# A change to a kernel

A Trainium2 kernel in Tile. Each change is traced through the code before it is run; then its result is given, and at the end why.

## The inputs

From the reference program:

~~~python
D_MODEL = 1024
BATCH = 1
SEQ = 256
DEPTH = 1
N_META = 16
CHUNK = 128
Q_BLOCK = 128
PAD = CHUNK - N_META
D_SSD = 2 * D_MODEL
SSD_HEAD_DIM = 64
H_SSD = D_SSD // SSD_HEAD_DIM
SSD_GROUPS = 4
D_STATE = 128
CONV_K = 4
CONV_DIM = D_SSD + 2 * SSD_GROUPS * D_STATE
H_ATT = 16
ATT_HEAD_DIM = 64
D_ATT = H_ATT * ATT_HEAD_DIM
N_COLS = D_SSD + CONV_DIM + H_SSD + D_ATT + 3 * D_ATT + H_ATT + 2 * D_MODEL
EPS = 1e-6
DEPTH_2 = 2
CONV_CH = 512
N_HEADS = 8
HEAD_DIM = 64
ATTN_CH = N_HEADS * HEAD_DIM
D_MIX = CONV_CH + ATTN_CH
D_IN = 2 * CONV_CH + 3 * ATTN_CH
CONV_K_2 = 31
GRID_W = 64
WIN_R = 8
WIN_C = 16
Q_CB = 16
N_CB = GRID_W // Q_CB
BAND_C = Q_CB + WIN_C
D_FF = 2816
N_EXPERTS = 8
TOP_K = 2
D_FF_EXPERT = 3584
MOE_BLK = 128
N_DENSE = (DEPTH_2 + 1) // 2
N_MOE = DEPTH_2 // 2
D_PLE = 256
LN_EPS = 1e-5
DEEPNORM_ALPHA = (2.0 * DEPTH_2) ** 0.25
DEEPNORM_BETA = (8.0 * DEPTH_2) ** -0.25
_drawn_inputs = setup_inputs
def setup_inputs(seed=0):
    out = dict(first_inputs(seed))
    for name, value in second_inputs(seed + 1).items():
        if name != "x":
            out[name + "_2"] = value
    return out
def setup_inputs(seed=0):
    import zlib
    import numpy as np
    out = dict(_drawn_inputs(seed))
    spreads = {}
    factors = {'b_in_2': 5.729,
     'conv_b_2': 5.953,
     'conv_ln_g_2': 7.331,
     'conv_ln_b_2': 14.11,
     'rpb_2': 64.0,
     'ple_gate_b_2': 25.535,
     'b_out_2': 3.403}
    for name, (base, spread) in spreads.items():
        noise = np.random.default_rng([zlib.crc32(name.encode()), seed]).standard_normal(out[name].shape)
        drawn = base * np.exp(spread * noise) if base else spread * noise
        out[name] = __import__('jax').numpy.asarray(drawn.astype(out[name].dtype))
    for name, factor in factors.items():
        out[name] = (out[name] * factor).astype(out[name].dtype)
    return out
~~~

## The kernel

This version passes the check below. Parts that the changes do not touch are left out, as marked.

~~~python
from contextlib import ExitStack
import numpy as np
import concourse.bass as bass
import concourse.tile as tile
from concourse import mybir
F32 = mybir.dt.float32
F32R = mybir.dt.float32r
BF16 = mybir.dt.bfloat16
I32 = mybir.dt.int32
AF = mybir.ActivationFunctionType
OP = mybir.AluOpType
AX = mybir.AxisListType
PSUM = bass.MemoryType.PSUM
P = 128
D = 1024
NT = 2
KD = 8
META = 16
TALL = META + NT * P
UNIT = 2048
HALVES = 2
RAW3 = 3
CKB = 1
NEG = -1e30
EPS = 1e-6
LN_EPS = 1e-5
ALPHA = 4.0 ** 0.25
FF = 2816
KF = FF // P
NE = 8
FE = 3584
NJ = FE // 512
def _kt(w):
    k, n = w.shape
    return w.reshape(k // P, P, n).transpose(1, 0, 2)
def _flat(a):
    return np.ascontiguousarray(a).reshape(P, -1)
def _cols(w):
    return [_flat(_kt(w[:, c:c + 256])) for c in range(0, w.shape[1], 256)]
def _rows(w, width):
    n = UNIT // width
    out = []
    for c in range(0, w.shape[1], width):
        t = _kt(w[:, c:c + width])
        out += [_flat(t[:, k:k + n]) for k in range(0, t.shape[1], n)]
    return out
O_Z, O_XS, O_B, O_C, O_DT, O_ZA, O_Q, O_K, O_V, O_F, O_G = (
# ... lines 48 to 53 left out
    def xbc(g):
        return (_cols(np.concatenate([w_in[:, O_B + P * g:O_B + P * (g + 1)],
                                      w_in[:, O_C + P * g:O_C + P * (g + 1)]], 1))
                + _cols(w_in[:, O_XS + 512 * g:O_XS + 512 * (g + 1)]))
# ... lines 58 to 69 left out
def _stream_mix(w, wo, pw, pg):
    u = _rows(pw, D)
    for c in range(0, 512, 256):
        u += _cols(w[:, c:c + 256]) + _cols(w[:, 512 + c:768 + c])
    for c in range(0, 512, 256):
        u += _cols(w[:, 1024 + c:1280 + c]) + _cols(w[:, 1536 + c:1792 + c])
    u += _rows(w[:, 2048:], 512)
    o = _rows(wo, 512)
    u += [o[1], o[3], o[0], o[2]]
    u += _rows(pg, 512)
    return u
def _stream_ffn(w1, w3, w2):
    u = []
    for c in range(0, FF, 256):
        u += _cols(w1[:, c:c + 256]) + _cols(w3[:, c:c + 256])
    t = np.concatenate([_kt(w2[:, :512]), _kt(w2[:, 512:])], 1)
    return u + [_flat(t[:, k:k + 4]) for k in range(0, 2 * KF, 4)]
def _stream_moe(w1, w3, w2):
    out = np.empty((NE, 6 * NJ, P, UNIT), np.float32)
    for e in range(NE):
        for j in range(NJ):
            c = slice(512 * j, 512 * j + 512)
            out[e, 6 * j:6 * j + 6] = (_rows(w1[e][:, c], 512) + _rows(w3[e][:, c], 512)
                                       + _rows(w2[e][c], 512))
    return out
def _consts():
    i = np.arange(P)
    ident = np.eye(P)
    tri = (i[:, None] <= i[None, :]) * 1.0
    stri = (i[:, None] < i[None, :]) * 1.0
    caus = np.where(i[None, :] > i[:, None], NEG, 0.0)
    sgn = np.where(i < 32, 1.0, -1.0)[:, None]
    iota = np.tile(i[None, :], (P, 1))
    e = np.arange(8)
    less = np.tile(((e[None, :] < e[:, None]) * 1.0).reshape(1, 64), (P, 1))
    return np.concatenate([ident, tri, stri, caus, sgn, iota, less], 1).astype(np.float32)
_, C_TRI, C_STRI, C_CAUS, C_SGN, C_IOTA, C_LESS = 0, 128, 256, 384, 512, 513, 641
N_CONST = 705
def _rpb_index():
    t = np.arange(256)
    r, c = t // 64, t % 64
    dr = r[None, :] - r[:, None] + 7
    dc = np.clip(c[None, :] - c[:, None] + 15, 0, 30)
    lo = np.clip(c - 8, 0, 48)[:, None]
    outside = (c[None, :] < lo) | (c[None, :] >= lo + 16)
    return dr, np.where(outside, 31, dc)
def _per_part(v):
    return np.ascontiguousarray(v.reshape(-1, P).T)
def _host(i):
# ... lines 119 to 137 left out
    for l in range(2):
        a["ws2"] += _stream_mix(g["w_in_2"][l], g["w_out_2"][l], g["ple_w_2"][l], g["ple_gate_w_2"][l])
        if l == 0:
            a["ws2"] += _stream_ffn(g["ffn_w1_2"][0], g["ffn_w3_2"][0], g["ffn_w2_2"][0])
        a["cols2"].append(np.concatenate(
            [_per_part(g["b_in_2"][l])] + [_per_part(g["conv_w_2"][l][t]) for t in range(31)]
            + [_per_part(g[n][l]) for n in ("conv_b_2", "conv_ln_g_2", "conv_ln_b_2")], 1))
        a["rows2"].append(np.stack([g[n][l] for n in ("b_out_2", "ln1_g_2", "ln1_b_2", "ple_gate_b_2",
                                                     "ln2_g_2", "ln2_b_2")]))
        t = np.pad(g["rpb_2"][l], ((0, 0), (0, 0), (0, 1)), constant_values=NEG)[:, dr, dc].reshape(4, 2, NT, P, NT * P)
        a["rpb"].append(t.transpose(0, 3, 1, 2, 4).reshape(4, P, 1024))
        a["pT"].append(_kt(np.ascontiguousarray(g["p_2"][l, 0].T)))
    a["ws2"], a["cols2"], a["rows2"], a["rpb"], a["pT"] = (
        np.stack(a[n]) for n in ("ws2", "cols2", "rows2", "rpb", "pT"))
# ... lines 152 to 155 left out
R_PRE, R_SSD, R_POST, R_AL = 0, 1024, 3072, 4096
def _steps(order):
    return [(e, order[:i].count(e)) for i, e in enumerate(order)]
def _moe_order(steps):
    out = []
    for i in range(len(steps) + 1):
        if i < len(steps):
            out += [(steps[i][0], 6 * steps[i][1] + t) for t in range(4)]
        if i:
            out += [(steps[i - 1][0], 6 * steps[i - 1][1] + t) for t in (4, 5)]
    return out
STEPS = _steps((0, 0, 0, 4, 0, 4, 0, 4, 0, 4, 0, 4, 4, 4) + (1, 5, 6, 7) * NJ + (2,) * NJ + (3,) * NJ)
WIDE = (1, 2, 3)
FIXED = [e for e, _ in _moe_order(STEPS)].index(4)
class Unit:
    def __init__(self, raw, parts, width):
        self.raw = raw.rearrange("p (k c) -> p k c", c=width)
        self.parts = [[t.rearrange("p (k c) -> p k c", c=width) for t in p] for p in parts]
        self.n = UNIT // width
    def __call__(self, k, c=slice(None)):
        i, k = divmod(k, self.n // len(self.parts))
        return [t[:, k, c] for t in self.parts[i]]
class Kern:
    def __init__(self, tc, ctx, A, nring=(3, 3)):
        self.tc, self.nc, self.A, self.ctx = tc, tc.nc, A, ctx
        nc = self.nc
        self.dram = ctx.enter_context(tc.tile_pool(name="dram", bufs=1, space=bass.MemoryType.DRAM))
        self.const = ctx.enter_context(tc.tile_pool(name="const", bufs=1))
        self.rawp = ctx.enter_context(tc.tile_pool(name="rawp", bufs=nring[0]))
        self.splp = ctx.enter_context(tc.tile_pool(name="splp", bufs=HALVES * nring[1]))
        self.small = ctx.enter_context(tc.tile_pool(name="small", bufs=2))
        self.ps = ctx.enter_context(tc.tile_pool(name="ps", bufs=1, space=PSUM))
        self.hold = ctx.enter_context(ExitStack())
        self.x1 = self.hold.enter_context(tc.tile_pool(name="hold", bufs=1, side="right")).tile([P, NT, D], F32, name="ha")
        self.raws, self.spls = [self.rawp] * nring[0], [self.splp] * (HALVES * nring[1])
        self.ahead, self.ready = 2, []
        self.srcs = [(A["ws"][i],) for i in range(A["ws"].shape[0])]
        self.srcs += [(A["ws2"][i],) for i in range(A["ws2"].shape[0])]
        if "wm" in A:
            self.srcs += [(A["wm"][0, u], e in WIDE) for e, u in _moe_order(STEPS)[:FIXED]]
    def load_ident(self):
        self.cst = self.const.tile([P, N_CONST], F32, name="cst")
        self.nc.scalar.dma_start(self.cst[:, :P], self.A["consts"][:, :P])
        self.ident = self.cst[:, :P]
    def load_consts(self):
# ... lines 201 to 205 left out
        self.ones = self.const.tile([P, P], F32, name="ones")
        nc.gpsimd.memset(self.ones, 1.0)
        self.identb = self.const.tile([P, P], BF16, name="identb")
        nc.vector.tensor_copy(self.identb, self.ident)
        self.nidentb = self.const.tile([P, P], BF16, name="nidentb")
        nc.vector.tensor_scalar(self.nidentb, self.ident, -1.0, None, op0=OP.mult)
        self.causb = self.const.tile([P, P], BF16, name="causb")
# ... lines 213 to 215 left out
    def bank(self, shape, name):
        return self.ps.tile(shape, F32, name=name, bufs=2 if name == "tp" else 3)
    def prepare(self, src, split=True):
        nc = self.nc
        raw = self.next_of(self.raws).tile([P, UNIT], F32, name="raw")
        nc.sync.dma_start(raw, src)
        out, w = [], UNIT // HALVES
        for i in range(HALVES if split else 0):
            splp = self.next_of(self.spls)
            hi = splp.tile([P, w], F32R, name="whi")
            lo = splp.tile([P, w], F32R, name="wlo")
            x = raw[:, w * i:w * i + w]
            nc.scalar.copy(hi, x)
            nc.vector.tensor_sub(lo, x, hi.bitcast(F32))
            out.append((hi, lo))
        return raw, out
    def next_of(self, pools):
        pools.append(pools.pop(0))
        return pools[-1]
    def rows_unit(self, width):
        while self.srcs and len(self.ready) <= self.ahead:
            self.ready.append(self.prepare(*self.srcs.pop(0)))
        return Unit(*self.ready.pop(0), width)
    def cols_unit(self):
        return self.rows_unit(256)
    def mm3(self, out, lhi, llo, rhi, rlo, start, stop):
        nc = self.nc
        nc.tensor.matmul(out, lhi, rhi, start=start, stop=False)
        nc.tensor.matmul(out, lhi, rlo, start=False, stop=False)
        nc.tensor.matmul(out, llo, rhi, start=False, stop=stop)
    def f_out(self, out, w, c, x, t0, t1):
        n = w.n
        for k in range(n):
            self.mm3(out, *w(k, slice(c, c + P)),
                     x[0][:, k, t0:t1], x[1][:, k, t0:t1], k == 0, k == n - 1)
    def t_out(self, outs, w, k0, x, t0, kall):
        n = w.n
        for tb in range(NT):
            for k in range(n):
                kk = k0 + k
                s = slice(t0 + tb * P, t0 + (tb + 1) * P)
                self.mm3(outs[tb], x[0][:, kk, s], x[1][:, kk, s], *w(k),
                         kk == 0, kk == kall - 1)
    def t_jobs(self, jobs, x, t0=0):
        for tb in range(NT):
            s = slice(t0 + tb * P, t0 + (tb + 1) * P)
            for outs, w, ks in jobs:
                for k, kk, start, stop in ks:
                    self.mm3(outs[tb], x[0][:, kk, s], x[1][:, kk, s], *w(k), start, stop)
    def split(self, hi, lo, src):
        self.nc.scalar.copy(hi, src)
        self.nc.vector.tensor_sub(lo, src, hi.bitcast(F32))
    def rstd(self, v, n=P):
        nc = self.nc
        y, t, p = (self.small.tile([P, 2], F32, name="rs_" + c)[:n, :v.shape[1]] for c in "ytp")
        nc.vector.tensor_scalar(y.bitcast(I32), v.bitcast(I32), -0.5, 1597463007.0,
                                op0=OP.mult, op1=OP.add)
        def vyy():
            if v.shape[1] == 1:
                nc.vector.scalar_tensor_tensor(t, y, v, y, op0=OP.mult, op1=OP.mult)
            else:
                nc.vector.tensor_mul(t, y, v)
                nc.vector.tensor_mul(t, t, y)
# ... lines 279 to 286 left out
    def row(self, pool, src, off, n, name, bufs=None, eng=None):
        t = pool.tile([P, n], F32, name=name, bufs=bufs)
        ap = bass.AP(tensor=src.tensor, offset=src.offset + off, ap=[[0, P], [1, n]])
        (eng or self.nc.scalar).dma_start(t, ap)
        return t
    def all_rows(self, src, r0, n, c0, width):
        w = src.shape[1]
        return bass.AP(tensor=src.tensor, offset=src.offset + r0 * w + c0, ap=[[0, P], [w, n], [1, width]])
    def rms_scale(self, x, n, width, scr, eps):
        nc = self.nc
        ss = self.small.tile([P, 1], F32, name="ss")[:n]
        nc.scalar.activation(scr, x, AF.Square, accum_out=ss)
        v = self.small.tile([P, 1], F32, name="ssv")[:n]
        nc.vector.tensor_scalar(v, ss, 1.0 / width, eps, op0=OP.mult, op1=OP.add)
        return self.rstd(v, n)
    def first_block(self):
        tc, nc, A = self.tc, self.nc, self.A
        with ExitStack() as ctx:
            ph = ctx.enter_context(tc.tile_pool(name="b1", bufs=1))
            u = (ph.tile([P, KD, TALL], F32R, name="uhi"), ph.tile([P, KD, TALL], F32R, name="ulo"))
            self.cols1 = ph.tile([P, 137], F32, name="cols1")
            with tc.tile_pool(name="dts", bufs=1, side="right") as rp:
                wdf = rp.tile([P, KD * 48], F32, name="wdf")
                al = rp.tile([P, 64], F32, name="al")
# ... lines 311 to 314 left out
            with tc.tile_pool(name="ssd", bufs=1, side="right") as sp:
                af = self.x1.rearrange("p a b -> p (a b)").rearrange("p (k t) -> p k t", t=NT * P)
                with tc.tile_pool(name="att", bufs=1) as ap:
# ... lines 318 to 322 left out
                yp = ctx.enter_context(tc.tile_pool(name="yT", bufs=1))
                y = (yp.tile([P, 16, NT * P], F32R, name="yhi"), yp.tile([P, 16, NT * P], F32R, name="ylo"))
                p1 = yp.tile([P, KD, NT * P], F32, name="p1")
                self.hgb = yp.tile([P, 16], F32, name="hgb")
# ... lines 327 to 334 left out
            self.rowp = self.hold.enter_context(tc.tile_pool(name="rows", bufs=1, side="right"))
            self.hctx = self.ctx.enter_context(ExitStack())
            self.hp = self.hctx.enter_context(tc.tile_pool(name="hT", bufs=1, side="right"))
            self.ple_load(0)
            with tc.tile_pool(name="mrg", bufs=1, side="right") as mp:
                return self.b1_merge(mp, yp, u, y, af, p1)
    def b1_gate(self, j, half, u, dst):
        w = self.cols_unit()
        for e in range(2):
            m = 8 * half + 2 * j + e
            acc = self.bank([P, NT * P], "acc")
            self.f_out(acc, w, e * P, u, META, TALL)
            self.nc.scalar.activation(dst[e], acc, AF.Tanh, scale=0.5, bias=self.hgb[:, m:m + 1])
    def b1_norm(self, u, others):
        tc, nc, A = self.tc, self.nc, self.A
        with tc.tile_pool(name="nrm", bufs=1, side="right") as pool:
            xs = []
            self.load_ident()
            xm = pool.tile([META, D], F32, name="xm")
            for tb in range(NT):
                x = pool.tile([P, D], F32, name=f"x{tb}")
# ... lines 356 to 363 left out
            for x, n, c0 in xs:
                xn = pool.tile([P, D], F32, name="xn", bufs=3)[:n]
# ... lines 366 to 374 left out
    def b1_dt(self, sc, rp, u, raw, al):
        tc, nc, A = self.tc, self.nc, self.A
        N = 48
        dsk = sc.tile([P, 32], F32, name="dsk")
        nc.vector.tensor_scalar(dsk, al[:, 32:], 0.5, None, op0=OP.mult)
        abc = rp.tile([P, 32], F32, name="abc")
        nc.scalar.activation(abc, al[:, 0:32], AF.Exp)
        nc.vector.tensor_scalar(abc, abc, -1.0, None, op0=OP.mult)
        with tc.tile_pool(name="dt", bufs=1, side="right") as pool:
            hi = pool.tile([P, KD, N], F32R, name="wdfh")
            lo = pool.tile([P, KD, N], F32R, name="wdfl")
# ... lines 386 to 389 left out
            sb = pool.tile([N, 1], F32, name="sb")
            nc.vector.tensor_mul(sb, self.cols1[:N, 0:1], self.sgn[:N])
            t = {n: pool.tile([N, TALL], F32, name="dt_" + n) for n in ("x", "e", "z", "q", "p")}
# ... lines 393 to 407 left out
            spt = rp.tile([P, 3, N], F32, name="spt")
# ... lines 409 to 413 left out
        adt = rp.tile([P, 3, 32], F32, name="adt")
# ... lines 415 to 431 left out
        acs = rp.tile([P, 3, 32], F32, name="acs")
        tot = rp.tile([P, 2, 32], F32, name="tot")
        nck = rp.tile([P, 3, 16], F32, name="nck")
# ... lines 435 to 439 left out
        dd = sc.tile([P, 2, 32], F32, name="dd")
# ... lines 441 to 446 left out
        cdec = sc.tile([P, 32], F32, name="cdec")
        nc.scalar.activation(cdec, tot[:, 1], AF.Exp)
        ea = sc.tile([P, 2, 32], F32, name="ea")
        nc.scalar.activation(ea, acs[:, 1:], AF.Exp)
        nc.vector.tensor_scalar(ea, ea, 0.5, None, op0=OP.mult)
        dth = sc.tile([P, 2, 32], F32, name="dth")
        nc.vector.tensor_scalar(dth, spt[:, 1:, :32], 0.125, None, op0=OP.mult)
        nacs = sc.tile([P, 2, 32], F32, name="nacs")
        nc.vector.tensor_scalar(nacs, acs[:, 1:], -1.0, None, op0=OP.mult)
        self.s = dict(nacs=nacs, dd=dd, cdec=cdec, ea=ea, dth=dth, dsk=dsk)
        nckn = rp.tile([P, 3, 16], F32, name="nckn")
        nc.vector.tensor_scalar(nckn[:M, 0], nck[:M, 0], -1.0, None, op0=OP.mult)
        nc.vector.tensor_scalar(nckn[:, 1:], nck[:, 1:], -1.0, None, op0=OP.mult)
        self.future = sc.tile([P, P], F32, name="future")
        nc.vector.tensor_scalar(self.future, tri, -NEG, NEG, op0=OP.mult, op1=OP.add)
        self.racs = self.dram.tile([32, NT * P], F32, name="racs")
        self.rnck = self.dram.tile([16, TALL], F32, name="rnck")
        for src, dst, n, ck in ((nckn, self.rnck, 16, cks),
# ... lines 465 to 468 left out
            t = rp.tile([32, TALL], F32, name="rows", bufs=2)[:n, :ck[-1][1]]
            nc.vector.tensor_copy(t, tp[:n, :ck[-1][1]])
            nc.scalar.dma_start(dst, t)
    def conv_tile(self, sp, ps, m, out):
        nc, c = self.nc, self.cols1
        w = [c[:, 25 + 24 * t + m:26 + 24 * t + m] for t in range(4)]
        acc = sp.tile([P, TALL], F32, name="cacc", bufs=2)
        nc.scalar.activation(acc, ps, AF.Identity, bias=c[:, 1 + m:2 + m], scale=w[3])
        for d in (1, 2, 3):
            nc.vector.scalar_tensor_tensor(acc[:, d:], ps[:, :TALL - d], w[3 - d], acc[:, d:],
                                           op0=OP.mult, op1=OP.add)
        th = sp.tile([P, TALL], F32, name="cth", bufs=1)
        nc.scalar.activation(th, acc, AF.Tanh, scale=0.5)
        nc.vector.scalar_tensor_tensor(out, th, 1.0, acc, op0=OP.add, op1=OP.mult)
    def b1_xbc(self, sp, g, u):
        nc = self.nc
        cks = ((0, META), (META, META + P), (META + P, TALL))
        bc = sp.tile([P, 2, TALL], F32, name="bc", bufs=2)
# ... lines 487 to 491 left out
        bt = sp.tile([P, 2, P], F32, name="bt", bufs=2)
# ... lines 493 to 498 left out
        for j in range(4):
# ... lines 500 to 503 left out
            x = sp.tile([P, TALL], F32, name="xf", bufs=4)
            self.conv_tile(sp, acc, 4 * g + j, x)
            xf.append(x)
        xt = sp.tile([P, 3, 512], F32, name="xt", bufs=2)
# ... lines 508 to 514 left out
    def b1_z(self, sp, g, u):
        nc = self.nc
        zw = sp.tile([P, NT, 512], F32, name="zw", bufs=2)
        zp = [self.bank([P, 512], "acc") for _ in range(NT)]
        for k0 in (0, 4):
            w = self.rows_unit(512)
            self.t_out(zp, w, k0, u, META, KD)
        for tb in range(NT):
            nc.scalar.activation(zw[:, tb], zp[tb], AF.Tanh, scale=0.5)
            nc.vector.scalar_tensor_tensor(zw[:, tb], zw[:, tb], 1.0, zp[tb], op0=OP.add, op1=OP.mult)
        return zw
    def b1_ssd(self, sp, g, parts, zw, y):
# ... lines 527 to 531 left out
        def hb(t, n=P):
            return t[:n, hs][:, :, None].to_broadcast([n, 8, 64])
        def v8(t):
            return t.rearrange("p (h d) -> p h d", d=64)
        xw = sp.tile([P, 512], F32, name="xw", bufs=1)
        h = [sp.tile([P, 512], F32, name=f"h{c}") for c in range(2)]
# ... lines 538 to 541 left out
        xw = sp.tile([P, 512], F32, name="xw", bufs=1)
# ... lines 543 to 547 left out
        for c in (1, 2):
# ... lines 549 to 551 left out
            seg = sp.tile([P, 8, P], F32, name="seg", bufs=3)
# ... lines 553 to 557 left out
            xd = sp.tile([P, 512], F32, name="xd", bufs=2)
# ... lines 559 to 565 left out
            yt = sp.tile([P, 512], F32, name="yt", bufs=2)
            t1 = sp.tile([P, 512], F32, name="xw", bufs=1)
            t2 = sp.tile([P, 512], F32, name="xw", bufs=1)
# ... lines 569 to 580 left out
    def b1_qkv(self, ap, g, u):
        nc = self.nc
        cks = ((0, META), (META, META + P), (META + P, TALL))
        q = ap.tile([P, 2, 2, NT * P], F32, name="q", bufs=2)
        nc.gpsimd.memset(q[64:, :, 0], 0.0)
        nc.gpsimd.memset(q[:64, :, 1], 0.0)
        k = ap.tile([P, 2, TALL], F32, name="k", bufs=2)
        v = ap.tile([P, 2, TALL], F32, name="v", bufs=1)
        vt = ap.tile([P, 3, 256], F32, name="vt", bufs=2)
        z = ap.tile([P, 2, NT * P], F32, name="z", bufs=2)
# ... lines 591 to 614 left out
    def b1_att(self, ap, g, q, k, vt, z, a):
        nc = self.nc
        last = None
        for hd in range(5):
            if hd < 4:
                new = self.b1_logits(ap, g, hd, q, k)
            if last:
# ... lines 622 to 632 left out
                pt = ap.tile([P, 3, P], F32, name="pt", bufs=2)
                pm = ap.tile([META, NT, P], F32, name="pm", bufs=2)
# ... lines 635 to 643 left out
    def b1_logits(self, ap, g, hd, q, k):
        nc = self.nc
        m, e = divmod(hd, 2)
        if hd == 0:
            self.ck = ap.tile([P, 4, TALL], F32, name="ck", bufs=CKB)
# ... lines 649 to 651 left out
        for tb in range(NT):
# ... lines 653 to 656 left out
            L = ap.tile([P, TALL], F32, name="L", bufs=4)[:, :n]
            mx = self.small.tile([P, 1], F32, name="mx", bufs=4)
            nc.vector.tensor_tensor_reduce(out=L, in0=sp, in1=ck[:, :n], scale=1.0, scalar=3e38,
                                           op0=OP.add, op1=OP.min, accum_out=mx)
            sm = self.small.tile([P, 1], F32, name="smx", bufs=4)
# ... lines 662 to 666 left out
    def b1_merge(self, mp, yp, u, y, af, p1):
        tc, nc, A = self.tc, self.nc, self.A
        T = NT * P
        a = self.transposed()
        self.split(a[0], a[1], af)
        mhi = mp.tile([P, KD, T], F32R, name="mhi")
        mlo = mp.tile([P, KD, T], F32R, name="mlo")
# ... lines 674 to 678 left out
        for j in range(4):
            ga = [mp.tile([P, T], F32, name="ga", bufs=4) for _ in range(2)]
# ... lines 681 to 691 left out
        outs = [[self.ps.tile([P, 512], F32, name="sm" if c * tb else "acc", bufs=3) for tb in range(NT)]
                for c in range(2)]
        gp = self.row(yp, A["rows1"], R_POST, D, "ylo", eng=nc.sync)
        xr = yp.tile([P, NT, D], F32, name="p1")
        for tb in range(NT):
            nc.sync.dma_start(xr[:, tb], A["x"][tb])
        ss = mp.tile([P, NT, 2], F32, name="ss2")
        scr = mp.tile([P, 512], BF16, name="scr")
        for some in ([(0, 0)], [(0, 4), (1, 0), (1, 4)]):
# ... lines 701 to 709 left out
        with tc.high_priority():
            for tb in range(NT):
                v = self.small.tile([P, 1], F32, name="ssv")
# ... lines 713 to 722 left out
    def layer_norm(self, x, out, g, b, n=D, eps=LN_EPS):
        nc = self.nc
        k = n // 512
        st = self.small.tile([P, 2, 6], F32, name="lnst")
        for j in range(k):
            nc.vector.bn_stats(st[:, j], x[:, 512 * j:512 * j + 512])
        mv = self.small.tile([P, 2], F32, name="lnmv")
        nc.vector.bn_aggr(mv, st[:, :k].rearrange("p a b -> p (a b)"))
        v = self.small.tile([P, 1], F32, name="lnv")
# ... lines 732 to 740 left out
    def to_f(self, h, tb, hT):
        for q in range(2):
            tp = self.bank([P, 4, P], "tp")
            for k in range(4):
                self.nc.tensor.transpose(tp[:, k], h[:, (4 * q + k) * P:(4 * q + k + 1) * P], self.ident)
            s = slice(tb * P, tb * P + P)
            self.split(hT[0][:, 4 * q:4 * q + 4, s], hT[1][:, 4 * q:4 * q + 4, s], tp)
    def rowk(self, src, off, name="row"):
        return self.row(self.rowp, src, off, D, "row", bufs=2)
    def second_block(self, hT, out):
        tc, nc = self.tc, self.nc
        keep = self.ctx.enter_context(tc.tile_pool(name="keep2", bufs=1))
        h, other = self.x1, keep.tile([P, NT, D], F32, name="hb")
        wr = keep.tile([P, KD * (NE + 2)], F32, name="wr")
        nc.scalar.dma_start(wr, self.A["wr"])
        self.gb = wr[:, KD * NE:]
        self.wr = tuple(keep.tile([P, KD, NE], F32R, name=n) for n in ("wrh", "wrl"))
# ... lines 758 to 767 left out
    def ple_load(self, l):
        T = NT * P
        pT = self.hp.tile([P, 2, T], F32, name="pT")
        self.nc.scalar.dma_start(pT, self.A["pT"][l])
        self.p = self.hp.tile([P, 2, T], F32R, name="phi"), self.hp.tile([P, 2, T], F32R, name="plo")
        self.split(*self.p, pT)
    def ple_prod(self, l):
        phi, plo = self.p
        self.pw = self.hp.tile([P, NT, D], F32, name="pw")
# ... lines 777 to 790 left out
    def transposed(self):
        return tuple(self.hp.tile([P, KD, NT * P], F32R, name=n) for n in ("hhi", "hlo"))
    def mix(self, l, h, hT, h1):
        tc, nc, A = self.tc, self.nc, self.A
        T = NT * P
        self.ple_prod(l)
        with ExitStack() as ctx:
            mp = ctx.enter_context(tc.tile_pool(name="mix", bufs=1, side="right"))
            cl = mp.tile([P, 156], F32, name="cols2")
            nc.scalar.dma_start(cl, A["cols2"][l])
            rows = [self.rowk(A["rows2"], (6 * l + j) * D) for j in range(3)]
            hb = mp.tile([P, 8], F32, name="hb")
            nc.vector.tensor_scalar(hb[:, :4], cl[:, 4:8], 0.5, None, op0=OP.mult)
            nc.vector.tensor_scalar(hb[:, 4:], cl[:, 8:12], 0.125, None, op0=OP.mult)
            u = mp.tile([P, 4, T + 30], F32, name="u")
            nc.gpsimd.memset(u[:, :, :15], 0.0)
            nc.gpsimd.memset(u[:, :, T + 15:], 0.0)
            cv = mp.tile([P, 4, T], F32, name="cv")
            for j in range(2):
                wa = self.cols_unit()
                wg = self.cols_unit()
                for e in range(2):
# ... lines 813 to 815 left out
                    a = mp.tile([P, T], F32, name="a", bufs=2)
# ... lines 817 to 819 left out
                    t = mp.tile([P, T], F32, name="gt", bufs=2)
                    nc.scalar.activation(t, pg, AF.Tanh, scale=0.5, bias=hb[:, m:m + 1])
                    nc.vector.scalar_tensor_tensor(u[:, m, 15:15 + T], t, 1.0, a, op0=OP.add, op1=OP.mult)
            q = mp.tile([P, 4, 2, T], F32, name="q")
            nc.gpsimd.memset(q[64:, :, 0], 0.0)
            nc.gpsimd.memset(q[:64, :, 1], 0.0)
            k = mp.tile([P, 4, T], F32, name="k")
            Ls = []
            def logits(hd):
                Ls.append(self.nb_logits(mp, hd, q, k, A["rpb"][l]))
# ... lines 830 to 846 left out
            v = mp.tile([P, NT, 512], F32, name="v")
# ... lines 848 to 853 left out
            cat = (mp.tile([P, KD, T], F32R, name="cathi"), mp.tile([P, KD, T], F32R, name="catlo"))
# ... lines 855 to 871 left out
            cn = mp.tile([P, NT, 512], F32, name="cn")
# ... lines 873 to 877 left out
            for m in range(4):
# ... lines 879 to 881 left out
                s = mp.tile([P, T], F32, name="cs", bufs=2)
                t = mp.tile([P, T], F32, name="ct", bufs=2)
# ... lines 884 to 889 left out
            outs = [[self.ps.tile([P, 512], F32, name="sm" if c * tb else "acc", bufs=3) for tb in range(NT)]
# ... lines 891 to 903 left out
    def nb_logits(self, mp, hd, q, k, rpb):
        nc = self.nc
        T = NT * P
        m, e = divmod(hd, 2)
        if e == 0:
            self.rb = mp.tile([P, 2, NT, T], F32, name="rb", bufs=2)
            nc.scalar.dma_start(self.rb.rearrange("p a b c -> p (a b c)"), rpb[m])
        out = []
        for tb in range(NT):
            sp = self.bank([P, T], "acc")
            nc.tensor.matmul(sp, q[:, m, e, tb * P:tb * P + P], k[:, m], start=True, stop=True)
            L = mp.tile([P, T], F32, name="L", bufs=6)
            mx = self.small.tile([P, 1], F32, name="mx", bufs=4)
# ... lines 917 to 919 left out
            sm = self.small.tile([P, 1], F32, name="smx", bufs=4)
# ... lines 921 to 925 left out
    def nb_out(self, mp, hd, L, v, cl, cat):
        nc = self.nc
        T = NT * P
# ... lines 929 to 936 left out
        pt = mp.tile([P, 2, T], F32, name="pt", bufs=2)
# ... lines 938 to 945 left out
    def ple(self, h, hT, r, pb):
        nc, A = self.nc, self.A
        with self.tc.tile_pool(name="ple", bufs=2, side="right") as pool:
            for c in range(2):
# ... lines 950 to 953 left out
                for tb in range(NT):
                    t = pool.tile([P, 512], F32, name="pg")
# ... lines 956 to 960 left out
    def dense(self, l, h, hT, h2):
        tc, nc, A = self.tc, self.nc, self.A
        T = NT * P
        with ExitStack() as ctx:
            fp = ctx.enter_context(tc.tile_pool(name="ffn", bufs=1, side="right"))
# ... lines 966 to 970 left out
            ghi = fp.tile([P, KF, T], F32R, name="ghi")
            glo = fp.tile([P, KF, T], F32R, name="glo")
            for j in range(FF // 256):
                w1 = self.cols_unit()
                w3 = self.cols_unit()
                for e in range(2):
# ... lines 977 to 979 left out
                    s = fp.tile([P, T], F32, name="s", bufs=3)
# ... lines 981 to 985 left out
            outs = [[self.ps.tile([P, 512], F32, name="sm" if c * tb else "acc", bufs=3) for tb in range(NT)]
# ... lines 987 to 1004 left out
    def moe(self, l, h, hT, out):
        tc, nc, A = self.tc, self.nc, self.A
        mm = nc.tensor.matmul
        with ExitStack() as ctx:
            raw2 = ctx.enter_context(tc.tile_pool(name="raw2", bufs=2))
            mp = ctx.enter_context(tc.tile_pool(name="moe", bufs=1))
            self.gat = ctx.enter_context(tc.tile_pool(name="gat", bufs=1))
            self.xgs, self.xns, self.ohs = [], [self.gat] * 2, [self.gat] * 2
            rctx = ctx.enter_context(ExitStack())
            raw3 = rctx.enter_context(tc.tile_pool(name="raw3", bufs=RAW3))
            self.raws = [raw2] * 2 + [raw3] * RAW3 + self.raws
            rctx2 = ctx.enter_context(ExitStack())
            rt = rctx2.enter_context(tc.tile_pool(name="rt", bufs=1))
            wrh, wrl = self.wr
            thi = mp.tile([P, NT, D], F32R, name="thi")
            tlo = mp.tile([P, NT, D], F32R, name="tlo")
            with tc.high_priority():
# ... lines 1022 to 1026 left out
                lt = rt.tile([NE, NT * P], F32, name="lt")
# ... lines 1028 to 1031 left out
                lg = rt.tile([P, NT, NE], F32, name="lg")
                nc.vector.tensor_copy(lg, lq)
                sel = rt.tile([P, NT, NE], F32, name="sel")
                for tb in range(NT):
                    gt = rt.tile([P, NE, NE], F32, name="gt", bufs=2)
                    eq = rt.tile([P, NE, NE], F32, name="eq", bufs=2)
# ... lines 1038 to 1051 left out
                pos = rt.tile([P, NT, NE], F32, name="pos")
                nc.vector.scalar_tensor_tensor(pos, pp[:, :2], 1.0, sel, op0=OP.add, op1=OP.mult)
                nc.vector.tensor_scalar(pos, pos, -1.0, None, op0=OP.add)
                mx = rt.tile([P, NT], F32, name="rmx")
                gs = rt.tile([P, NT], F32, name="rsum")
                gate = rt.tile([P, NT, NE], F32, name="gate")
# ... lines 1058 to 1064 left out
                cnt = rt.tile([P, NE], F32, name="cnt")
# ... lines 1066 to 1069 left out
            gt = rt.tile([P, NE, NE], F32, name="gt", bufs=2)
            eq = rt.tile([P, NE, NE], F32, name="eq", bufs=2)
            key = rt.tile([P, NE], F32, name="key")
# ... lines 1073 to 1076 left out
            rank = rt.tile([P, NE], F32, name="rank")
            nc.vector.tensor_reduce(rank, gt, axis=AX.X, op=OP.add)
            perm = rt.tile([P, NE, NE], F32, name="perm")
            nc.vector.tensor_tensor(perm, rank[:, None, :].to_broadcast([P, NE, NE]),
                                    iota[:, :, None].to_broadcast([P, NE, NE]), op=OP.is_equal)
            def choose(dst, src, ind, n):
                nc.vector.tensor_mul(eq[:, :n], ind, src[:, None, :].to_broadcast([P, n, NE]))
                nc.vector.tensor_reduce(dst, eq[:, :n], axis=AX.X, op=OP.add)
            whof = rt.tile([P, NE + 5], F32, name="whof")
            choose(whof[:, :NE], iota, perm, NE)
            caps = rt.tile([P, NE + 1], F32, name="caps")
# ... lines 1088 to 1091 left out
            ovf = rt.tile([P, NE + 1], F32, name="ovf")
# ... lines 1093 to 1096 left out
            order = rt.tile([P, NE + 1], F32, name="order")
            choose(order[:, :NE], ovf[:, :NE], self.less, NE)
            nc.vector.tensor_reduce(order[:, NE:], ovf[:, :NE], axis=AX.X, op=OP.add)
            ind = rt.tile([P, 4, NE + 1], F32, name="ind")
            for i in range(4):
                nc.vector.scalar_tensor_tensor(ind[:, i], order, float(i), ovf, op0=OP.is_equal, op1=OP.mult)
            def overflowing(dst, src):
                some = rt.tile([P, NE + 1], F32, name="some", bufs=2)
                nc.vector.tensor_copy(some[:, :NE], src)
                nc.vector.tensor_copy(some[:, NE:], src[:, 0:1])
                if dst[1] is not None:
                    nc.vector.tensor_sub(some, some, dst[1])
                each = rt.tile([P, 4, NE + 1], F32, name="each", bufs=2)
                nc.vector.tensor_mul(each, ind, some[:, None, :].to_broadcast([P, 4, NE + 1]))
                nc.vector.tensor_reduce(dst[0], each, axis=AX.X, op=OP.add)
            overflowing((whof[:, NE:NE + 4], None), whof[:, :NE])
            who = mp.tile([P, NE + 5], I32, name="who")
            nc.vector.tensor_copy(who, whof)
            posp = mp.tile([P, NT, NE + 5], F32, name="posp")
            gatep = mp.tile([P, NT, NE + 5], F32, name="gatep")
# ... lines 1117 to 1130 left out
            raw4 = ctx.enter_context(tc.tile_pool(name="raw4", bufs=1, side="right"))
            self.raws = [raw4] + self.raws
            self.ahead = 3
            self.mp = ctx.enter_context(tc.tile_pool(name="exp", bufs=1, side="right"))
            self.xgs, self.xns, self.ohs = [], [self.gat] * 2, [self.gat] * 2
            def narrow():
                self.raws = [p for p in self.raws if p is not raw3]
            def widen():
                rctx.close()
                more = ctx.enter_context(tc.tile_pool(name="more", bufs=1, side="right"))
                self.xgs = [more] * 4
                self.xns = [more] * 3 + self.xns
                self.ohs = [more] * 4 + self.ohs
                self.ya = more
            es = [nc.sync.value_load(who[0:1, i:i + 1], min_val=0, max_val=NE - 1) for i in range(1, NE)]
            self.srcs += [(A["wm"][0, u] if e == 0 else self.wsrc(es[e - 1], u), e in WIDE)
                          for e, u in _moe_order(STEPS)[FIXED:]]
            a, b = P, P // 2
            fin, stats, gb = [], [], []
            def rows():
                for i in range(2):
                    t = self.ya.tile([P, D], F32, name=f"y{5 + i}")
                    for c in range(2):
                        acc = self.bank([P, 4, P], "acc")
                        for k in range(4):
                            at = KD * i + 4 * c + k
                            mm(acc[:, k], self.gb[:, at:at + 1].to_broadcast([P, P]), self.ident, start=True, stop=True)
                        nc.scalar.copy(t[:, 512 * c:512 * c + 512], acc.rearrange("p a b -> p (a b)"))
                    gb.append(t)
                fin.extend(self.ya.tile([P, D], F32, name=n) for n in ("y7", "y8"))
                stats.append(self.mp.tile([P, NT, 2, 6], F32, name="stats"))
            def done(sums):
                self.last_norm(r, sums, fin, stats[0], *gb, out)
            self.passes(posp, gatep, STEPS, r, first, [
                {4: [(4, b)]}, {1: [(1, a), (NE, b)], 5: [(5, b)]},
                {6: [(6, b)], 7: [(7, b)]}, {2: [(2, a)]}, {3: [(3, a)]}], (NE, 4, 5, 6, 7), {2: narrow, 3: widen, len(STEPS) - NJ: rows}, done)
            n = nc.values_load(who[0:1, NE + 4:], min_val=0, max_val=4)
            with ExitStack() as some:
                for i in range(4):
                    some.enter_context(tc.If(n > i))
                    e = nc.sync.value_load(who[0:1, NE + i:NE + i + 1], min_val=0, max_val=NE - 1)
                    steps = _steps((0,) * NJ)
                    self.srcs, self.ready = [(self.wsrc(e, u),) for _, u in _moe_order(steps)], []
                    self.passes(posp, gatep, steps, r, {}, [{0: [(NE + 1 + i, a)]}], done=done)
    def last_norm(self, x, sums, out, st, g, b, dst):
        nc = self.nc
        cc = [slice(512 * i, 512 * i + 512) for i in range(2)]
        xs = []
        for c in range(2):
            xs.append(next(sums))
            for tb in range(NT):
                nc.vector.bn_stats(st[:, tb, c], xs[c][tb])
        mv = self.small.tile([P, NT, 2], F32, name="mv2", bufs=1)
        for tb in range(NT):
            nc.vector.bn_aggr(mv[:, tb], st[:, tb].rearrange("p a b -> p (a b)"))
        v = self.small.tile([P, NT], F32, name="lnv2", bufs=1)
        nc.vector.tensor_scalar(v, mv[:, :, 1], LN_EPS, None, op0=OP.add)
        r = self.rstd(v)
        for tb in range(NT):
            mu, rr = mv[:, tb, 0:1], r[:, tb:tb + 1]
            if tb == 0:
                o = out[tb][:, 768:]
                m = self.small.tile([P, 1], F32, name="lnm")
                nc.vector.scalar_tensor_tensor(m, mu, -1.0, rr, op0=OP.mult, op1=OP.mult)
                nc.scalar.activation(o, xs[1][tb][:, 256:], AF.Identity, scale=rr, bias=m)
                nc.vector.tensor_mul(o, o, g[:, 768:])
                nc.vector.tensor_add(o, o, b[:, 768:])
            for c in range(2):
                n = 512 - 256 * (c > tb)
                s = slice(512 * c, 512 * c + n)
                o = out[tb][:, s]
                nc.vector.scalar_tensor_tensor(o, xs[c][tb][:, :n], mu, g[:, s], op0=OP.subtract, op1=OP.mult)
                nc.vector.scalar_tensor_tensor(o, o, rr, b[:, s], op0=OP.mult, op1=OP.add)
                nc.sync.dma_start(dst[tb][:, cc[c]], out[tb][:, cc[c]])
        for tb in range(NT):
            nc.scalar.copy(x[:, tb, cc[1]], xs[1][tb])
    def wsrc(self, e, u):
        return self.A["wm"][bass.ds(e, 1), u].rearrange("a p c -> (a p) c")
    def one_hot(self, pos, group):
        oh = self.gat.tile([P, NT, 2 * P], F32R, name="oh")
        at = 0
        for e, n in sum(group.values(), []):
            for tb in range(NT):
                self.nc.vector.tensor_scalar(oh[:, tb, at:at + n], self.iota[:, :n], pos[:, tb, e:e + 1], None,
                                             op0=OP.is_equal)
            at += n
        return oh
    def gather(self, gate, group, oh):
        nc = self.nc
        mm = nc.tensor.matmul
        blocks = sum(group.values(), [])
        starts = [sum(n for _, n in blocks[:i]) for i in range(len(blocks) + 1)]
        width = starts[-1]
        gsl = self.gat.tile([P, 3], F32, name="gsl", bufs=2)
        xs = [tuple(self.turn_of(self.xgs, [P, KD, P], "xg") for _ in range(2)) if n == P else
              (self.turn_of(self.xns, [P, KD, 64], "xn", F32),) for _, n in blocks]
        for k in range(0, KD, 2):
            for i, src in enumerate(self.t):
                acc = self.bank([P, 2, 2 * P], "acc")
                for q in range(2):
# ... lines 1231 to 1233 left out
                for (_, n), at, x in zip(blocks, starts, xs):
                    src, dst = acc[:, :, at:at + n], x[i if n == P else 0][:, k:k + 2]
                    if n == P or i == 0:
                        nc.scalar.copy(dst, src)
                    else:
                        nc.vector.tensor_add(dst, dst, src)
        gp = self.bank([P, 3], "sm")
        out = []
        for i, ((e, n), at, x) in enumerate(zip(blocks, starts, xs)):
            tp = self.bank([P, NT, P], "tp")
            for tb in range(NT):
# ... lines 1245 to 1249 left out
            nc.scalar.copy(ohT, tp)
            out.append((e, x, ohT, gsl[:, i:i + 1]))
        nc.vector.tensor_copy(gsl[:, :len(blocks)], gp[:, :len(blocks)])
        return {e: [out.pop(0) for _ in b] for e, b in group.items()}
    def turn_of(self, pools, shape, name, dtype=F32R):
        pool = self.next_of(pools)
        return pool.tile(shape, dtype, name=name, bufs=pools.count(pool))
    def passes(self, pos, gate, steps, r, got, groups, aside=(), events={}, done=None):
        todo, left, ys = None, None, {}
        groups = list(groups)
        for i, step in enumerate(steps + [None]):
            new = None
            if i in events:
                events[i]()
            for e, _ in steps[i:i + (3 if i > 5 else 1)]:
                if e not in got:
                    got.update(self.gather(gate, groups[0], self.one_hot(pos, groups.pop(0))))
            if step:
                e, j = step
                new = (e, j, self.hidden([b[1] for b in got[e]]))
            if left:
                self.scatter(left, r)
                left = None
            if not step:
                break
            if todo:
                e, j, gs = todo
                if j == 0:
                    ys[e] = [self.ya.tile([P, D], F32, name=f"y{7 if b[0] == 4 else b[0]}") if b[0] in aside else
                             [self.bank([P, 512], "sm") for _ in range(2)] for b in got[e]]
                    ys[e] = [[y[:, :512], y[:, 512:]] if b[0] in aside else y for y, b in zip(ys[e], got[e])]
                self.down(ys[e], gs, j, [b[0] in aside for b in got[e]])
                if j == NJ - 1:
                    left = self.scaled(ys[e], got[e])
            todo = new
        done(self.last_sums(r, todo, ys, got, aside))
    def last_sums(self, r, todo, ys, got, aside):
        nc = self.nc
        e, j, gs = todo
        here = [b[0] in aside for b in got[e]]
        cc = [slice(512 * i, 512 * i + 512) for i in range(2)]
        def scatter(c, parts):
            for tb in range(NT):
                for i, (_, ohT, t) in enumerate(parts):
                    nc.tensor.matmul(outs[tb], ohT[:, tb], t, start=c == 0 and i == 0, stop=i == len(parts) - 1)
                if c == 0:
                    nc.vector.tensor_add(r[:, tb, cc[0]], r[:, tb, cc[0]], outs[tb])
        self.down(ys[e], gs, j, here, (0,))
        outs = [self.bank([P, 512], "acc") for _ in range(NT)]
        parts = self.scaled(ys[e], got[e], (0,))
        self.down(ys[e], gs, j, here, (1,), {1: lambda: scatter(0, parts)})
        yield [r[:, tb, cc[0]] for tb in range(NT)]
        outs = [self.bank([P, 512], n) for n in ("acc", "sm")]
        for tb in range(NT):
            nc.tensor.matmul(outs[tb], self.ident, r[:, tb, cc[1]], start=True, stop=False)
        with self.tc.high_priority():
            parts = self.scaled(ys[e], got[e], (1,))
            scatter(1, parts)
        yield outs
    def hidden(self, xs):
        nc, mp = self.nc, self.mp
        hs = [[], []]
        for i in range(2):
# ... lines 1313 to 1318 left out
            for x, acc in zip(xs, accs):
                if len(x) == 1 or i == 0:
                    t = mp.tile([P, 512], F32, name="eg", bufs=3)
                    nc.scalar.activation(t, acc, AF.Copy if len(x) == 1 else AF.Silu)
                    acc = t
                hs[i].append(acc)
        out = []
        for x, s, t in zip(xs, *hs):
            if len(x) == 2:
                gh = mp.tile([P, 4, P], F32R, name="egs", bufs=4)
# ... lines 1329 to 1332 left out
                gl = mp.tile([P, 4, P], F32R, name="egs", bufs=4)
                self.split(gh, gl, tp)
                out.append((gh, gl))
            else:
                sums = []
                for a in (s, t):
# ... lines 1339 to 1341 left out
                    g = mp.tile([P, 4, 64], F32, name="gd" if not sums else "gt", bufs=2 if sums else 4)
                    nc.vector.tensor_reduce(g, tp.rearrange("p k (h s) -> p k s h", h=2), axis=AX.X, op=OP.add)
                    sums.append(g)
                g = sums[0]
                nc.scalar.activation(g, g, AF.Silu)
                nc.vector.tensor_mul(g, g, sums[1])
                out.append((g,))
        return out
    def pair(self, out, x, kx, w, k, first, last, n):
        if len(x) == 2:
            self.mm3(out, x[0][:, kx], x[1][:, kx], *w(k), first and k == 0, last and k == n - 1)
        else:
            h = 64 * (k % 2)
            self.nc.tensor.matmul(out[h:h + 64], x[0][:, kx], w.raw[:, k], start=first and k < 2,
                                  stop=last and k >= n - 2)
    def down(self, ys, gs, j, aside, halves=(0, 1), between={}):
        nc = self.nc
        outs = [[self.ps.tile([P, 512], F32, name=n, bufs=3) for n in ("acc", "sm")] if a else y
                for y, a in zip(ys, aside)]
        for c in halves:
            w = self.rows_unit(512)
            for y, g, a in zip(outs, gs, aside):
                for k in range(4):
                    self.pair(y[c], g, k, w, k, a or j == 0, a or j == NJ - 1, 4)
                    if k in between:
                        between[k]()
            for y, o, a in zip(ys, outs, aside):
                if not a:
                    continue
                if j == 0:
                    nc.scalar.copy(y[c], o[c])
                else:
                    nc.vector.tensor_add(y[c], y[c], o[c])
    def scaled(self, ys, blocks, halves=(0, 1)):
        nc, mp = self.nc, self.mp
        out = []
        for c in halves:
            for y, (_, _, ohT, gate) in zip(ys, blocks):
                yh = mp.tile([P, 512], F32R, name="yh", bufs=2)
                yl = mp.tile([P, 512], F32R, name="yl", bufs=2)
                nc.scalar.activation(yh, y[c], AF.Copy, scale=gate)
                nc.vector.scalar_tensor_tensor(yl, y[c], gate, yh.bitcast(F32), op0=OP.mult, op1=OP.subtract)
                out += [(c, ohT, yh), (c, ohT, yl)]
        return out
    def scatter(self, parts, r):
        nc = self.nc
        for c in range(2):
            some = [p for p in parts if p[0] == c]
            for tb in range(NT):
                acc = self.bank([P, 512], "acc")
                for i, (_, ohT, t) in enumerate(some):
                    nc.tensor.matmul(acc, ohT[:, tb], t, start=i == 0, stop=i == len(some) - 1)
                cc = slice(512 * c, 512 * c + 512)
                nc.vector.tensor_add(r[:, tb, cc], r[:, tb, cc], acc)
def _program(tc, A, out):
    with ExitStack() as ctx:
        k = Kern(tc, ctx, A)
        k.second_block(k.first_block(), out)
def kernel(**inputs):
    import concourse.bacc as bacc
    from concourse.bass_utils import run_bass_kernel_spmd
    arrays = {k: np.ascontiguousarray(v) for k, v in _host(inputs).items()}
    nc = bacc.Bacc("TRN2", target_bir_lowering=False, num_devices=1)
    aps = {k: nc.dram_tensor(f"in_{k}", v.shape, mybir.dt.from_np(v.dtype), kind="ExternalInput").ap()
           for k, v in arrays.items()}
    out = nc.dram_tensor("out_0", (NT, P, D), F32, kind="ExternalOutput").ap()
    with tile.TileContext(nc) as tc:
        _program(tc, aps, out)
    r = run_bass_kernel_spmd(nc, [{f"in_{k}": v for k, v in arrays.items()}], core_ids=[0])
    return np.asarray(r.results[0]["out_0"]).reshape(1, NT * P, D)
~~~

## The check

Each version is built for the chip and then run in the instruction-level simulator with its race detector on. The run must end, and the outputs must be finite and agree with the reference within bounds. A version can fail by a data race, a semaphore race, a deadlock, NaN or inf, wrong values, a read of memory that it has not written, or a refusal by the build. The simulator fills memory that was never written with NaN and refuses most reads of bytes that still belong to an earlier tile. Tile gives a tile its slot at its first write; tiles of one tag take their slots in the order in which the code first writes them, while other ready work may be reordered; a deadlock over slots is found when the kernel is built. The race detector takes semaphore waits and drains, with what follows from them, as order. Queue order serves between TensorE's matmuls and transposes, except in the row-tile case below; on another engine it does not order a compute instruction's write after an earlier compute instruction's read, whatever the distance. It also counts as data races, when nothing orders them, two engines on one PSUM bank and 32-partition quadrant, reads included; two matmuls from different row tiles of one tiling mode into one bank and quadrant; and two Pool instructions in which different Q7 cores both read or both write the same 16 partitions, the cores being counted from each operand's start partition. A wait on an engine's compute instruction covers its earlier compute instructions. Most reads of SBUF or PSUM bytes last written under another tensor's name are refused, padding included.

## Change 1, to the kernel above

~~~diff
--- before.py
+++ after.py
@@ -164,9 +164,20 @@
         if i:
             out += [(steps[i - 1][0], 6 * steps[i - 1][1] + t) for t in (4, 5)]
     return out
-STEPS = _steps((0, 0, 0, 4, 0, 4, 0, 4, 0, 4, 0, 4, 4, 4) + (1, 5, 6, 7) * NJ + (2,) * NJ + (3,) * NJ)
+def _mixed():
+    small = [e for e in (0, 4, 5, 6, 7) for _ in range(NJ)]
+    out = [small.pop(0) for _ in range(4)]
+    for _ in range(NJ):
+        for e in (1, None, None, None, 2, None):
+            out.append(small.pop(0) if e is None else e)
+    for i in range(NJ):
+        out.append(3)
+        if i % 2 == 0 and small:
+            out.append(small.pop(0))
+    return _steps(out)
+STEPS = _mixed()
 WIDE = (1, 2, 3)
-FIXED = [e for e, _ in _moe_order(STEPS)].index(4)
+FIXED = next(i for i, (e, _) in enumerate(_moe_order(STEPS)) if e)
 class Unit:
     def __init__(self, raw, parts, width):
         self.raw = raw.rearrange("p (k c) -> p k c", c=width)
@@ -1139,7 +1150,7 @@
                 rctx.close()
                 more = ctx.enter_context(tc.tile_pool(name="more", bufs=1, side="right"))
                 self.xgs = [more] * 4
-                self.xns = [more] * 3 + self.xns
+                self.xns = [more] * 2 + self.xns
                 self.ohs = [more] * 4 + self.ohs
                 self.ya = more
             es = [nc.sync.value_load(who[0:1, i:i + 1], min_val=0, max_val=NE - 1) for i in range(1, NE)]
@@ -1157,13 +1168,14 @@
                             mm(acc[:, k], self.gb[:, at:at + 1].to_broadcast([P, P]), self.ident, start=True, stop=True)
                         nc.scalar.copy(t[:, 512 * c:512 * c + 512], acc.rearrange("p a b -> p (a b)"))
                     gb.append(t)
-                fin.extend(self.ya.tile([P, D], F32, name=n) for n in ("y7", "y8"))
                 stats.append(self.mp.tile([P, NT, 2, 6], F32, name="stats"))
             def done(sums):
+                if not fin:
+                    fin.extend(self.ya.tile([P, D], F32, name=n) for n in ("y7", "y8"))
                 self.last_norm(r, sums, fin, stats[0], *gb, out)
             self.passes(posp, gatep, STEPS, r, first, [
-                {4: [(4, b)]}, {1: [(1, a), (NE, b)], 5: [(5, b)]},
-                {6: [(6, b)], 7: [(7, b)]}, {2: [(2, a)]}, {3: [(3, a)]}], (NE, 4, 5, 6, 7), {2: narrow, 3: widen, len(STEPS) - NJ: rows}, done)
+                {4: [(4, b)], 1: [(1, a), (NE, b)]}, {2: [(2, a)], 5: [(5, b)]},
+                {6: [(6, b)], 7: [(7, b)]}, {3: [(3, a)]}], (NE, 1, 2, 4, 5, 6, 7), {2: narrow, 3: widen, len(STEPS) - 6: rows}, done)
             n = nc.values_load(who[0:1, NE + 4:], min_val=0, max_val=4)
             with ExitStack() as some:
                 for i in range(4):
@@ -1275,7 +1287,7 @@
             if todo:
                 e, j, gs = todo
                 if j == 0:
-                    ys[e] = [self.ya.tile([P, D], F32, name=f"y{7 if b[0] == 4 else b[0]}") if b[0] in aside else
+                    ys[e] = [self.ya.tile([P, D], F32, name="y" + ".96.5757"[b[0]] if b[0] < NE else "y8") if b[0] in aside else
                              [self.bank([P, 512], "sm") for _ in range(2)] for b in got[e]]
                     ys[e] = [[y[:, :512], y[:, 512:]] if b[0] in aside else y for y, b in zip(ys[e], got[e])]
                 self.down(ys[e], gs, j, [b[0] in aside for b in got[e]])
~~~

### Trace

1. Hunks in order.
- `_mixed()` replaces the literal order in `STEPS`. It touches the order of weight units and of `hidden`, `down`, `scaled` and `gather`. `FIXED` becomes the first unit whose expert is not 0.
- `widen`: `self.xns = [more] * 2 + self.xns`, so tag `xn` has 2 slots in `more` instead of 3.
- `fin` (tags `y7`, `y8`) is now made inside `done`.
- Groups become {4, 1+NE}, {2, 5}, {6, 7}, {3}. `aside` gains 1 and 2. `rows` moves to index 50.
- The `y` names come from `".96.5757"`: 1 is y9, 2 is y6, 4 and 6 are y5, 5 and 7 are y7, NE is y8.

2. The order by hand. `small` has 35 entries and 4 are popped first.
- Indices 0-3 are 0,0,0,0.
- Rounds start at 4+6r: 4:1, 5-7:0, 8:2, 9:4; 10:1, 11-13:4, 14:2, 15:4; 16:1, 17-18:4, 19:5, 20:2, 21:5.
- Then 22:1, 23-25:5, 26:2, 27:5; 28:1, 29:5, 30-31:6, 32:2, 33:6; 34:1, 35-37:6, 38:2, 39:6; 40:1, 41-43:7, 44:2, 45:7.
- The tail from 46 is 3,7,3,3,7,3,3,7,3,3.
- The total is 56 and each expert appears 7 times. Last steps: 0 at 7, 4 at 18, 5 at 29, 6 at 39, 1 at 40, 2 at 44, 7 at 53, 3 at 55.

3. Does `FIXED` still cut at a unit of expert 0? Indices 0 to 3 give 4+6+6+6 = 22 units, all of expert 0. Index 4 opens with expert 1. `self.srcs` takes `[:FIXED]` and later `[FIXED:]`, so the two halves join.

4. Does each `groups.pop(0)` fetch the expert that is asked for?
- i=4 looks at `steps[4:5]` and finds 1, which takes {4, 1, NE}, width 64+128+64 = 256. This fits `[P, 2, 2 * P]`.
- i=6 looks at 0,0,2 and takes {2, 5}, width 192.
- i=28 looks at 1,5,6 and takes {6, 7}.
- i=44 looks at 2,7,3 and takes {3}.
- The expert matches every time.

5. Slots of `xn`. The turns are 4 and NE in `more`, 5 and 6 in `gat`, 7 in `more`.
- 5 is gathered at i=6 beside expert 0's tile, which makes two of two.
- 6 at i=28 follows the last `hidden` of 0 (index 7).
- 7 at i=28 follows the last `hidden` of 4 (index 18).
- These fit. `xg` has 4 slots for 1 and 2, and 3 arrives at i=44 after the last use of 1 at index 40.

6. `y` names.
- y5 serves 4 (down at i=10 to 19), 6 (31 to 40), then `rows` at 50.
- y7 serves 5 (20 to 30), 7 (42 to 54), then `fin`.
- y6 serves 2 until i=45, then `rows`.
- y8 serves NE until i=41, then `fin`.
- No two lives overlap.

7. PSUM tag `sm`, 3 buffers. Expert 0 holds two until `scaled` at i=8, and expert 3 holds two at the end. An aside `down` takes the third. The bank names in `hidden` are left out. No printed line asks for a fourth at once.

8. Tag `gsl`: `gsl = self.gat.tile([P, 3], F32, name="gsl", bufs=2)`, one tile per `gather` call. The entry `out.append((e, x, ohT, gsl[:, i:i + 1]))` keeps a column as `gate`. It is read last by `nc.scalar.activation(yh, y[c], AF.Copy, scale=gate)` and the following `scalar_tensor_tensor` in `scaled`. So a tile lives until the last expert of its group is scaled, at that expert's last index plus 1.
- {0}: until i=8.
- {4, 1, NE}: written at i=4, until i=41, because expert 1 ends at 40.
- {2, 5}: written from i=6, until i=45.
- {6, 7}: written at i=28, until i=54.

9. Is the third tile at i=6 already a deadlock? Slots are held by {0} and {4, 1}. The copy `nc.vector.tensor_copy(gsl[:, :len(blocks)], gp[:, :len(blocks)])` must come after `scaled` of 0 at i=8. Its source `gp` keeps the third `sm` bank meanwhile. The downs at i=6, 7 and 8 are all of expert 0 and write the two banks it already holds. In the printed lines nothing before `scaled` of 0 needs this copy, so the work of i=8 can be placed first. The same kind of delay existed in the old order at i=14, where {6, 7} waited for `scaled` of 4 in that same iteration. This one resolves.

10. The fourth tile at i=28. Slots are held by {4, 1, NE} and {2, 5}. The earliest release is that of {4, 1, NE}, after `scaled` of expert 1 at i=41. Who needs {6, 7} before then? Expert 6 ends at index 39: i=40 runs its last `down` with j=6, and `left = self.scaled(ys[e], got[e])` reads the `gsl` of {6, 7}. That is one iteration before expert 1's `scaled`.

11. Could the scheduler place expert 1's `scaled` ahead of expert 6's? Both create `yh = mp.tile([P, 512], F32R, name="yh", bufs=2)` and likewise `yl`. Tiles of one tag are first written in code order.
- Expert 6's first `yh` write is the activation that takes its scale from the {6, 7} column.
- That column is written only after the `gsl` slot is free.
- The slot frees only after expert 1's activations, which write later `yh` tiles and so cannot precede expert 6's.
- The chain closes: `yh` of 6 → `gsl` {6, 7} → release of `gsl` {4, 1, NE} → `scaled` of 1 → `yh` of 6.
- The other slot, {2, 5}, frees only after `scaled` of 2 at i=45, whose `yh` is later still.

12. Did the old order avoid this? There {6, 7} waited for 4, scaled at i=14 before any `scaled` of 5, 6 or 7. {2} at i=40 waited for 5, scaled at i=40, while 2 itself was scaled much later. The new cycle comes from grouping 1 with 4 and 2 with 5 while both wide experts outlive 6.

13. Space. `more` gains one y tag (4096 bytes per partition) and loses one `xn` (8*64*4 = 2048), a growth of 2048. The total cannot be formed with lines left out, so a refusal for space is possible but not shown.

14. `ohT` lines are left out. If they use `self.ohs`, the turns are more ×4, gat ×2, more ×2, and each reused slot is past its scatter (4 at i=20, 1 at i=42).

15. Weighing. The order, groups, units and y names hold together. The `gsl` cycle rests on printed lines alone and on the rule of order within a tag, so no reordering escapes it. It should be met when the slots are allotted during the build. A refusal for space is a lesser possibility. The forecast is a deadlock over the two `gsl` slots.

Verdict before the run: it deadlocks (chance of passing: 4 in 100).

### Result

The version deadlocked.

~~~text
DeadlockException: Deadlock detected!
Tile gsl_13529 (needed by I-13611, InstTensorCopy from kernel.py::1264) is waiting for a slot of tag 'gsl' (without tag= or offset=, a tile's tag is its name) of pool 'gat' (bufs=2); all of that tag's slots are held by gsl_10910, gsl_11251.
Tile raw_15127 (needed by I-15128, InstDMACopy from kernel.py::232) is waiting for a slot of tag 'raw' (without tag= or offset=, a tile's tag is its name) of pool 'rawp' (bufs=3); all of that tag's slots are held by raw_14980, raw_15112, raw_15118.
If the tiles on a line above must be live at the same time, raise bufs= for their tag or give some of them another tag.
  line 1420, in kernel: with tile.TileContext(nc) as tc:
~~~

## Trying a fix

Steps 10 and 11 already found this fault. By the trace's order, gsl_13529 is the {6, 7} tile, needed by the copy I-13611 at line 1264, while gsl_10910 and gsl_11251 are {4, 1, NE} and {2, 5}. The stalled raw_15127 follows from it. Three slots are needed.

~~~diff
--- before.py
+++ after.py
@@ -1234,5 +1234,5 @@
         starts = [sum(n for _, n in blocks[:i]) for i in range(len(blocks) + 1)]
         width = starts[-1]
-        gsl = self.gat.tile([P, 3], F32, name="gsl", bufs=2)
+        gsl = self.gat.tile([P, 3], F32, name="gsl", bufs=3)
         xs = [tuple(self.turn_of(self.xgs, [P, KD, P], "xg") for _ in range(2)) if n == P else
               (self.turn_of(self.xns, [P, KD, 64], "xn", F32),) for _, n in blocks]
~~~

With three slots {6, 7} at index 28 reuses the slot of expert 0, scaled at 8, and {3} at 44 reuses that of {4, 1, NE}, last read at 41. No cycle through `yh` remains. The tag grows by one tile of 12 bytes per partition plus padding. The remaining risks are total space, with one more y tag in `more`, and a second wait in the left-out lines. A pass is likely. Chance of passing: 82 in 100.

The patched version passed the check.

The run confirms that a third `gsl` slot removes the stall and that the rest of the reordering builds, fits and computes right in the simulator; the patched version was not run on a chip. The patch cures the fault for the check and gives up nothing of the change, only one small tile of space. That `raw_15127` follows from the first wait, and that expert 0's tile takes a slot, rest partly on left-out lines. No second place needs mending.

## Why change 1 failed

The check's rule that tiles of one tag are first written in code order decides the case: no later `yh` tile can be written before expert 6's, so neither held slot can free. The passing kernel was protected by its order. Expert 4 was alone in its group and scaled at i=14, and 1 and 5 were both scaled by i=40. At most three of these tiles need to be live at once.

On a chip. The build stops while the instructions are being ordered, so no program exists and nothing reaches a chip.

The trace in hindsight. The forecast was right. Step 8 listed how long the `gsl` tiles of {0}, {4, 1, NE}, {2, 5} and {6, 7} live, not that of {3}, which is gathered only at i=44, and steps 10 and 11 decided the case. Step 7 overlooked one demand: at i=5 `down` runs 1 and NE, both now in `aside`, and asks for two `sm` banks while expert 0 holds two. The first can be copied out before the second is written, so it resolves. The patched version keeps the whole reordering, so it settles the space doubt of step 13 and the other slot doubts of steps 5 to 7. Steps 5, 7 and 9 assume one block for expert 0, whose first gather is left out. Step 14 guesses at the left-out `ohT` lines.

To carry over. When a change reorders or regroups work whose per-group tiles rotate in a few slots, list each tile's first write and last reader. Then check that the reader freeing a slot does not have to wait, through a dependency or through the code order of another tag, for work that needs the waiting tile.
